# Transformer encoder with neighbourhood and dilated attention and Strassen-type feed-forward

A Trainium2 kernel in Tile, and a series of changes to it. Each change is traced through the code, then its result is given.

The kernel cuts every weight product into steps of four quarters. Each step loads a weight tile, `prep` splits it into a high and a low F32R part, and the quarters issue matmuls on TensorE into eight PSUM banks. In the feed-forward, `gemm_pair` treats pairs of k-tiles either as "s" steps with eight products or as "x" steps with seven products, most of them of sums; together the products go to banks "1" to "7" and "S". `begin` combines banks "1", "6", "7" and "5" into the tile `C` after the last "x" step, and `end` adds banks "2", "4", "S" and "3" in the last step, unless `split_end` is set. The order of issue is the order of the code, through `tc.manual_schedule()`, and Tile adds the semaphores and the slot waits.

## The inputs

The reference program's inputs, by name, type and shape:

~~~text
x: float32 [1, 256, 2048]
na_norm: float32 [2048]
na_wqkv: float32 [2048, 6144]
na_rpb: float32 [16, 15, 31]
na_wo: float32 [2048, 2048]
ffn0_norm: float32 [2048]
ffn0_w1: float32 [2048, 8192]
ffn0_w2: float32 [8192, 2048]
dil_norm: float32 [2048]
dil_wqkv: float32 [2048, 9216]
dil_wo: float32 [1024, 2048]
ffn1_norm: float32 [2048]
ffn1_w1: float32 [2048, 8192]
ffn1_w2: float32 [8192, 2048]
final_norm: float32 [2048]
~~~

## The kernel

This version passes the check below. Parts that the changes do not touch are left out, as marked.

~~~python
from contextlib import ExitStack
import concourse.bass as bass
import concourse.tile as tile
from concourse import mybir
from concourse.masks import make_identity
from concourse._compat import with_exitstack
F32 = mybir.dt.float32
F32R = mybir.dt.float32r
AF = mybir.ActivationFunctionType
ALU = mybir.AluOpType
AX = mybir.AxisListType
P = 128
T = 256
D = 2048
KT = D // P
NB = D // 512
HD = 128
DFF = 8192
EPS = 1e-6
SCALE = HD ** -0.5
GRID_W = 64
ROWS = T // GRID_W
RPB = 15 * 31
class Step:
    def __init__(self, kind, loads, quarters):
        self.kind = kind
        self.loads = loads
        self.quarters = quarters
        self.evac = []
        self.after = [[] for _ in range(4)]
        self.tasks = [[] for _ in range(4)]
        self.post = []
        self.hi, self.lo = [None] * 8, [None] * 8
@with_exitstack
def tile_encoder(ctx: ExitStack, tc: tile.TileContext, ins, out):
    nc = tc.nc
    const = ctx.enter_context(tc.tile_pool(name="const", bufs=1))
    xpool = ctx.enter_context(tc.tile_pool(name="xpool", bufs=4))
    opool = ctx.enter_context(tc.tile_pool(name="opool", bufs=4))
    wpool = ctx.enter_context(tc.tile_pool(name="wpool", bufs=3))
    hlpool = ctx.enter_context(tc.tile_pool(name="hlpool", bufs=4))
    small = ctx.enter_context(tc.tile_pool(name="small", bufs=4))
    psum = ctx.enter_context(tc.tile_pool(name="psum", bufs=1, space=bass.MemoryType.PSUM))
    ctx.enter_context(tc.manual_schedule())
    x = const.tile([P, 2, D], F32, name="x")
    ident = const.tile([P, P], F32, name="ident")
    make_identity(nc, ident)
    warm = const.tile([P, 1], F32, name="warm")
    nc.vector.memset(warm, 1.0)
    nc.scalar.sqrt(warm, warm)
    gT = const.tile([P, 4, KT], F32, name="gT")
    namask = const.tile([P, GRID_W], F32, name="namask")
    banks = psum.tile([P, 8, 512], F32, name="banks")
    class Part:
        pool = guard = None
        def begin(self, name):
            self.end()
            self.name = name
            self.guard = tc.tile_pool(name=name, bufs=1, reuse_waits="tile")
            self.pool = self.guard.__enter__()
        def end(self):
            if self.guard is not None:
                self.guard.__exit__(None, None, None)
                self.guard = None
    part = Part()
    part.begin("attention")
    def scratch(shape, name):
        if part.name[0] == "f":
            return part.pool.tile(shape, F32, name=name, tag="t", bufs=2)
        return part.pool.tile(shape, F32, name=name, tag="p", bufs=5)
    class Banks:
        pair, single = 2, 1
        spare, order = [], None
        def acc(self):
            self.pair, self.order = (self.pair + 1) % 3, None
            return banks[:, 2 * self.pair:2 * self.pair + 2, :]
        def misc(self):
            if steps[now["i"]].kind == "a":
                self.single = 1 - self.single
                n = 6 + self.single
            else:
                n = self.spare.pop(0)
            return banks[:, n, :].rearrange("p (a t) -> p a t", t=T)
    now = {"i": 0}
    ps = Banks()
    x_in = ins["x"].rearrange("(t p) d -> p t d", p=P)
    steps = []
    def load(i):
        if i >= len(steps):
            return
        s = steps[i]
        s.w = wpool.tile([P, 4, 512], F32, name="w", tag="w")
        if i:
            for src, lo, hi in s.loads:
                nc.sync.dma_start(s.w[:, lo:hi, :], src)
    def load_half(i, u):
        nc.sync.dma_start(steps[i].w[:, 2 * u:2 * u + 2, :], steps[i].loads[0][0][:, 2 * u:2 * u + 2, :])
    def subtract(engine, out, a, b):
        engine.tensor_tensor(out=out, in0=a, in1=b, op=ALU.subtract)
    def add(engine, out, a, b):
        engine.tensor_tensor(out=out, in0=a, in1=b, op=ALU.add)
    def two_parts(s, u):
        hi = hlpool.tile([P, 2, 512], F32R, name="wh", tag="wh")
        lo = hlpool.tile([P, 2, 512], F32R, name="wl", tag="wl")
        for a in range(2):
            s.hi[2 * u + a], s.lo[2 * u + a] = hi[:, a, :], lo[:, a, :]
        return hi, lo
    def prep(i, n):
        if i >= len(steps):
            return
        s = steps[i]
        if s.kind == "x":
            prep_x(s, n)
        elif n in (1, 3):
            u = n // 2
            if s.kind == "s":
# ... lines 117 to 119 left out
            if i == 0:
                for a in range(2):
                    split(hi[:, a], lo[:, a], part[:, a])
            else:
                split(hi, lo, part)
    def prep_x(s, n):
        w = s.w
        if n == 0:
            t = s.sums = part.pool.tile([P, 4, 512], F32, name="sums", tag="sums", bufs=1)
            add(nc.vector, t[:, 0:2, :], w[:, 1:3, :], w[:, 0, :].unsqueeze(1).to_broadcast([P, 2, 512]))
            add(nc.vector, t[:, 2, :], t[:, 1, :], w[:, 1, :])
            add(nc.vector, t[:, 3, :], t[:, 2, :], w[:, 3, :])
        elif n == 1:
            hi, lo = two_parts(s, 1)
            split(hi, lo, w[:, 2:4, :])
            s.hs = part.pool.tile([P, 4, 512], F32R, name="hs", tag="hs", bufs=2)
            nc.scalar.copy(s.hs, s.sums)
        elif n == 2:
            ls = part.pool.tile([P, 4, 512], F32R, name="ls", tag="ls", bufs=2)
            subtract(nc.vector, ls, s.sums, s.hs.bitcast(F32))
            for a in range(4):
                s.hi[4 + a], s.lo[4 + a] = s.hs[:, a, :], ls[:, a, :]
        else:
            hi, lo = two_parts(s, 0)
            split(hi[:, 1, :], lo[:, 1, :], w[:, 1, :])
    def block(w, k, c):
        return w[k, c // 512].rearrange("p (a n) -> p a n", n=512)
    def split(dst_hi, dst_lo, src):
        nc.scalar.copy(dst_hi, src)
        nc.vector.tensor_tensor(out=dst_lo, in0=src, in1=dst_hi.bitcast(F32), op=ALU.subtract)
    def three(o, left, right, start, stop):
        nc.tensor.matmul(o, left[0], right[0], start=start, stop=False)
        nc.tensor.matmul(o, left[0], right[1], start=False, stop=False)
        nc.tensor.matmul(o, left[1], right[0], start=False, stop=stop)
    def gemm_cols(w, col, xT, nk, done):
        acc = {}
        made = []
        for k in range(nk):
            def quarter(s, n, k=k):
                if k == 0:
                    if s is steps[0]:
                        n = (0, 2, 1, 3)[n]
                    if n % 2 == 0:
                        acc[n // 2] = ps.acc()
                    js, parts = range(n // 2 * 2, n // 2 * 2 + 2), range(n % 2 * 2, n % 2 * 2 + 2)
                else:
                    js, parts = range(4), (n,)
                for j in js:
                    o = acc[j // 2][:, j % 2, :]
                    cs = slice(j * P, (j + 1) * P)
                    for a in parts:
                        xt = xT[k][:, a]
                        first = k == 0 and a == 0
                        last = k == nk - 1 and a == 3
                        nc.tensor.matmul(o, s.hi[a][:, cs], xt.rearrange("p h t -> p (h t)"),
                                         start=first, stop=False)
                        nc.tensor.matmul(o[:, :T], s.lo[a][:, cs], xt[:, 0, :],
                                         start=False, stop=last)
            s = Step("a", [(block(w, k, col), 0, 4)], quarter)
            steps.append(s)
            made.append(s)
        for j in range(2):
            def ev(j=j):
                b = part.pool.tile([P, 2, T], F32, name="b", tag="b", bufs=2)
                nc.scalar.copy(b, acc[j][:, :, T:])
                z = part.pool.tile([P, 2, T], F32, name="z", tag="z", bufs=2)
                nc.vector.tensor_tensor(out=z, in0=acc[j][:, :, :T], in1=b, op=ALU.add)
                acc[("z", j)] = z
            made[-1].evac.append(ev)
        made[-1].post.append(lambda: done([acc[("z", j)] for j in range(2)]))
        return made
    def products(o, s, xt, a, ts_, start, stop):
        xh, xl = xt[:, a, 0, ts_], xt[:, a, 1, ts_]
        three(o, (xh, xl), (s.hi[a], s.lo[a]), start, stop)
    def gemm_rows(w, col, xT, ks, acc, first_k, last_k):
        made = []
        for k in ks:
            def quarter(s, a, k=k):
                if k == first_k and a == 0:
                    pair = ps.acc()
                    for tb in range(2):
                        acc[tb] = pair[:, tb, :]
                for tb in range(2):
                    products(acc[tb], s, xT[k], a, slice(tb * P, (tb + 1) * P),
                             k == first_k and a == 0, k == last_k and a == 3)
            s = Step("a", [(block(w, k, col), 0, 4)], quarter)
            steps.append(s)
            made.append(s)
        return made
    def sum_banks():
        if ps.order is None:
            l = ps.pair
            a, b = (l + 1) % 3, (l + 2) % 3
            ps.order = [2 * a, 2 * a + 1, 2 * b, 2 * b + 1, 6, 7, 2 * l, 2 * l + 1]
        order, ps.order = ps.order, ps.order[4:] + ps.order[:4]
        ps.spare = order[4:]
        return {q: order[n] for n, q in enumerate(("2", "4", "S", "3", "1", "6", "7", "5"))}
    STD = {(0, 0): "2", (0, 1): "3", (1, 0): "4", (1, 1): "S"}
    def gemm_pair(w, cp, A, sums_of, order, finish, split_end=False):
        made, q = [], {}
        first_x = [n for n, o in enumerate(order) if o[0] == "x"]
        touched = set()
        def left(pair, which):
            t, u = A[pair // 2], 2 * (pair % 2)
            if which in ("S2", "S3", "S4"):
                c = sums_of[pair]
                return [c[:, h, ("S3", "S2", "S4").index(which), :] for h in range(2)]
            a, ts_ = {"A11": (0, 0), "A12": (1, 0), "S1": (0, 1), "A21": (0, 1), "A22": (1, 1)}[which]
            return [t[:, u + a, h, ts_ * P:(ts_ + 1) * P] for h in range(2)]
        def product(bank, a, b, last):
            if not q:
                q.update({k: banks[:, n, :] for k, n in sum_banks().items()})
            three(q[bank], a, b, bank not in touched, last)
            touched.add(bank)
        X = (("1", "A11", 2), ("2", "A12", 3), ("6", "S2", 6), ("7", "S3", 4), ("5", "S1", 5), ("4", "A22", 7),
             ("3", "S4", 1))
        for n, (kind, pair) in enumerate(order):
            k, u = pair // 2, pair % 2
            loads = [(w[k, 2 * cp + c].rearrange("p (a n) -> p a n", n=512)[:, 2 * u:2 * u + 2, :],
                      2 - 2 * c, 4 - 2 * c) for c in (1, 0)]
            if kind == "x":
                def quarter(s, m, pair=pair, n=n):
                    for bank, a, b in X[2 * m:2 * m + 2]:
                        product(bank, left(pair, a), (s.hi[b], s.lo[b]), n == first_x[-1] and bank in "1567")
            else:
                def quarter(s, m, pair=pair, n=n):
                    tb, c = ((0, 0), (1, 0), (1, 1), (0, 1))[m]
                    for kk in range(2):
                        b = 2 * (1 - c) + kk
                        a = (("A11", "A12"), ("A21", "A22"))[tb][kk]
                        product(STD[tb, c], left(pair, a), (s.hi[b], s.lo[b]), n == len(order) - 1 and kk == 1)
            s = Step(kind, loads, quarter)
            s.even = pair % 2 == 0
            steps.append(s)
            made.append(s)
        if split_end:
            ends = made[-2:]
            for e, s in enumerate(ends):
                def quarter(s, m, e=e):
                    tb, m = m // 2, m % 2
                    pair = order[len(order) - 2 + m][1]
                    for kk in range(2):
                        b = 2 * (1 - e) + kk
                        a = (("A11", "A12"), ("A21", "A22"))[tb][kk]
                        product(STD[tb, e], left(pair, a), (ends[m].hi[b], ends[m].lo[b]), m == 1 and kk == 1)
                s.quarters = quarter
        def begin(m):
            if m == 0:
                C = q["C"] = part.pool.tile([P, 4, 512], F32, name="C", tag="C")
                nc.scalar.copy(C[:, 0, :], q["1"])
                q["U"] = scratch([P, 512], "U")
                subtract(nc.vector, q["U"], q["6"], C[:, 0, :])
            elif m == 1:
                subtract(nc.vector, q["C"][:, 2, :], q["U"], q["7"])
            elif m == 2:
                add(nc.vector, q["C"][:, 1, :], q["U"], q["5"])
            else:
                add(nc.vector, q["C"][:, 3, :], q["C"][:, 2, :], q["5"])
        def end(m):
            C = q["C"]
            if m == 0:
                add(nc.vector, C[:, 0, :], C[:, 0, :], q["2"])
            elif m == 1:
                subtract(nc.vector, C[:, 2, :], q["4"], C[:, 2, :])
            elif m == 2:
                add(nc.vector, C[:, 3, :], C[:, 3, :], q["S"])
            else:
                add(nc.vector, C[:, 1, :], C[:, 1, :], q["3"])
        s = made[first_x[-1] + 1]
        for m in range(4):
            s.after[m].append(lambda m=m: begin(m))
            if not split_end:
                made[-1].after[m].append(lambda m=m: end(m))
        finish(made, q)
        return made
    class Norm:
        def __init__(self, n, perm, pairs=()):
            self.n, self.perm = n, perm
            self.pairs, self.sums = pairs, {}
            self.xT = [None] * NB
            self.ss = small.tile([P, 2, NB], F32, name="ss", tag="ss", bufs=2)
        def squares(self, c):
            for tb in range(2):
                junk = scratch([P, 512], "junk")
                nc.scalar.activation(junk, x[:, tb, c * 512:(c + 1) * 512], AF.Square,
                                     accum_out=self.ss[:, tb, c:c + 1])
        def transposes(self, c, half):
            self.tp = ps.misc()
            for a in range(2):
                kt = 4 * c + 2 * half + a
                for tb in range(2):
                    nc.tensor.transpose(self.tp[:, a, tb * P:(tb + 1) * P], x[:, tb, kt * P:(kt + 1) * P], ident)
        def parts(self, c, half):
            if half == 0:
                self.xT[c] = xpool.tile([P, 4, 2, T], F32R, name="xT", tag="xT")
            xT = self.xT[c]
            if 2 * c + half in self.pairs:
                raw = scratch([P, 2, T], "gx")
                for a in range(2):
                    k = 4 * c + 2 * half + a
                    nc.scalar.activation(raw[:, a, :], self.tp[:, a, :], AF.Copy, scale=gT[:, self.n, k:k + 1])
                self.sums[2 * c + half] = part.pool.tile([P, 2, 3, P], F32R, name="xs", tag="xs", bufs=len(self.pairs))
                sums_and_parts(raw, xT, half, self.sums[2 * c + half])
                return
            for which, a in [(which, 2 * half + a) for which in ("hi", "lo") for a in range(2)]:
                src = self.tp[:, a % 2, :]
                hi, lo = xT[:, a, 0, :], xT[:, a, 1, :]
                if self.perm:
                    src = src.rearrange("p (j s r) -> p r s j", s=4, r=4)
# ... lines 329 to 331 left out
                if which == "hi":
                    nc.scalar.activation(hi, src, AF.Copy, scale=g)
                elif self.perm:
                    gx = scratch([P, T], "gx")
                    nc.vector.tensor_scalar(out=gx.rearrange("p (r s j) -> p r s j", s=4, r=4), in0=src,
                                            scalar1=g, scalar2=None, op0=ALU.mult)
                    nc.vector.tensor_tensor(out=xT[:, a, 1, :], in0=gx, in1=xT[:, a, 0, :].bitcast(F32),
                                            op=ALU.subtract)
                else:
                    nc.vector.scalar_tensor_tensor(out=lo, in0=src, scalar=g, in1=hi.bitcast(F32),
                                                   op0=ALU.mult, op1=ALU.subtract)
        def rstd(self):
            r = rsqrt_mean(self.ss)
            self.r = r
            self.rw = small.tile([P, 2, P], F32, name="rw", tag="rw", bufs=1)
            nc.vector.tensor_copy(self.rw, r.unsqueeze(2).to_broadcast([P, 2, P]))
        def rows(self):
            self.bc_ps = ps.misc()
            for tb in range(2):
                nc.tensor.matmul(self.bc_ps[:, 0, tb * P:(tb + 1) * P], self.rw[:, tb, :], ident,
                                 start=True, stop=True)
        def rows_out(self):
            self.bc = small.tile([P, T], F32, name="rbc", tag="rbc", bufs=1)
            src, dst = self.bc_ps[:, 0, :], self.bc
            if self.perm:
                src = src.rearrange("p (j s r) -> p r s j", s=4, r=4)
                dst = dst.rearrange("p (r s j) -> p r s j", s=4, r=4)
            nc.vector.tensor_copy(dst, src)
        def cols(self):
            self.r_ps = ps.misc()
            for tb in range(2):
                nc.tensor.matmul(self.r_ps[:, 0, 2 * tb:2 * tb + 2], self.bc[:, tb * P:(tb + 1) * P],
                                 ident[:, 0:2], start=True, stop=True)
        def cols_out(self):
            self.r = small.tile([P, 2], F32, name="rstd", tag="rstd", bufs=2)
            nc.vector.tensor_copy(self.r, self.r_ps[:, 0, 0:4].rearrange("p (t u) -> p t u", u=2)[:, :, 0])
    def sums_and_parts(raw, t, half, sums):
        c = scratch([P, 3, P], "c")
        a11, a21, a12, a22 = raw[:, 0, :P], raw[:, 0, P:], raw[:, 1, :P], raw[:, 1, P:]
        subtract(nc.vector, c[:, 0, :], a11, a21)
        subtract(nc.vector, a21, a21, a22)
        subtract(nc.vector, c[:, 1, :], a11, a21)
        subtract(nc.vector, c[:, 2, :], a12, c[:, 1, :])
        hi, lo = (t[:, 2 * half:2 * half + 2, h, :] for h in range(2))
        nc.scalar.copy(hi, raw)
        nc.scalar.copy(sums[:, 0], c)
        subtract(nc.vector, lo, raw, hi.bitcast(F32))
        subtract(nc.vector, sums[:, 1], c, sums[:, 0].bitcast(F32))
    def rsqrt_mean(ss):
        a = small.tile([P, 2], F32, name="ms", tag="ms", bufs=2)
        nc.vector.tensor_reduce(out=a, in_=ss, op=ALU.add, axis=AX.X)
        nc.vector.tensor_scalar(out=a, in0=a, scalar1=1.0 / D, scalar2=EPS, op0=ALU.mult, op1=ALU.add)
        r = small.tile([P, 2], F32, name="rstd", tag="rstd", bufs=2)
        nc.scalar.sqrt(r, a)
        nc.vector.reciprocal(r, r)
        u = small.tile([P, 2], F32, name="ru", tag="ru", bufs=2)
# ... lines 388 to 391 left out
        return r
    def add_rows(made, col_block, acc, norm, chunk_done):
        cs = slice(col_block * 512, (col_block + 1) * 512)
        for tb in range(2):
            made[-1].evac.append(lambda tb=tb: nc.vector.tensor_tensor(
                out=x[:, tb, cs], in0=x[:, tb, cs], in1=acc[tb], op=ALU.add))
        if norm is not None:
            made[-1].post.append(lambda: norm().squares(col_block))
        if chunk_done is not None:
            chunk_done(made[-1], col_block)
    later = []
    late = []
    def run_late():
        if late:
            late.pop(0)()
    fin = []
    def at(i, pe=None, post=None, quarter=1):
        later.append((i, pe, post, quarter))
    later_after = []
    def at_after(i, n, f):
        later_after.append((i, n, f))
    def pending_norm(get, bc):
        def chunk_done(step, c, delay=0):
            i = steps.index(step)
            for half in range(2):
                at(i + 1 + delay, lambda half=half: get().transposes(c, half), lambda half=half: get().parts(c, half),
                   quarter=1 + half)
            if c == NB - 1:
                at(i, None, lambda: get().rstd())
                if bc:
                    at(i + 2, lambda: get().rows(), lambda: get().rows_out())
                if get().perm:
                    at(i + 3, lambda: get().cols(), lambda: get().cols_out())
        return chunk_done
# ... lines 426 to 429 left out
    def split_v(acc, r):
        hi = part.pool.tile([P, 2, 512], F32R, name="v", tag="mid", bufs=9)
        lo = part.pool.tile([P, 2, 512], F32R, name="v", tag="mid", bufs=9)
        for tb in range(2):
            nc.scalar.activation(hi[:, tb, :], acc[tb], AF.Copy, scale=r[:, tb:tb + 1])
        for tb in range(2):
            nc.vector.scalar_tensor_tensor(out=lo[:, tb, :], in0=acc[tb], scalar=r[:, tb:tb + 1],
                                           in1=hi[:, tb, :].bitcast(F32), op0=ALU.mult, op1=ALU.subtract)
        return hi, lo
    class NaHeads:
        def __init__(self, c):
            self.c = c
        def load_bias(self, h):
            if h == 0:
                pool, tag = ((opool, "o"), (part.pool, "bias"))[self.c % 2]
                self.bias = pool.tile([P, 4, 6, GRID_W], F32, name="bias", tag=tag)
            for e in range(2):
                nc.sync.dma_start(self.bias[e * GRID_W:(e + 1) * GRID_W, h],
                                  bass.AP(rpb.tensor, (self.c * 4 + h) * RPB + (5 - e) * 31 - 48,
                                          [[1, GRID_W], [31, 6], [1, GRID_W]]))
        def mask_bias(self):
            v = self.bias.rearrange("p h o c -> p (h o) c")
            nc.vector.tensor_tensor(out=v, in0=v, in1=namask.unsqueeze(1).to_broadcast([P, 24, GRID_W]),
                                    op=ALU.add)
        def qk(self, which):
            t = [part.pool.tile([P, 4, T], F32R, name="qk", tag="mid", bufs=9) for _ in range(2)]
            setattr(self, which, t)
            scale = SCALE if which == "q" else 1.0
            def done(zs):
                for z in zs:
                    nc.vector.scalar_tensor_tensor(
                        out=z, in0=z, scalar=scale, in1=n0.bc.unsqueeze(1).to_broadcast([P, 2, T]),
                        op0=ALU.mult, op1=ALU.mult)
                for j, z in enumerate(zs):
                    split(t[0][:, 2 * j:2 * j + 2, :], t[1][:, 2 * j:2 * j + 2, :], z)
            return done
        def v_out(self, acc):
            self.v = split_v(acc, n0.r)
        def s1_pe(self, h):
            s = ps.misc()
            self.s = s
            for tb in range(2):
                three(s[:, tb, :], [q[:, h, tb * P:(tb + 1) * P] for q in self.q],
                      [k[:, h, :] for k in self.k], True, True)
        def s1_post(self, h):
            p = part.pool.tile([P, 2, T], F32, name="p", tag="p", bufs=5)
            for tb in range(2):
                nc.vector.tensor_tensor(out=p[:, tb, :].rearrange("p (r c) -> p r c", c=GRID_W),
                                        in0=self.s[:, tb, :].rearrange("p (r c) -> p r c", c=GRID_W),
                                        in1=self.bias[:, h, 2 - 2 * tb:6 - 2 * tb, ::-1], op=ALU.add)
            softmax(p)
            setattr(self, f"p{h}", p)
        def s2_pe(self, h):
            pt = ps.misc()
            self.pt = pt
            p = getattr(self, f"p{h}")
            for kt in range(2):
                for tb in range(2):
                    nc.tensor.transpose(pt[:, kt, tb * P:(tb + 1) * P], p[:, tb, kt * P:(kt + 1) * P], ident)
        def s2_post(self, h):
            t = [part.pool.tile([P, 2, T], F32R, name="pT", tag="p", bufs=5) for _ in range(2)]
            split(t[0], t[1], self.pt)
            setattr(self, f"pT{h}", t)
        def s3_pe(self, h):
            o = ps.misc()
            self.o = o
            pT = getattr(self, f"pT{h}")
            for kt in range(2):
                three(o[:, 0, :], [v[:, kt, h * P:(h + 1) * P] for v in self.v], [t[:, kt, :] for t in pT],
                      kt == 0, kt == 1)
        def s3_post(self, h):
            if na_oT[self.c] is None:
                na_oT[self.c] = opool.tile([P, 4, 2, T], F32R, name="oT", tag="o")
            t = na_oT[self.c]
            split(t[:, h, 0, :], t[:, h, 1, :], self.o[:, 0, :])
    def softmax(p):
        m = small.tile([P, 2], F32, name="m", tag="m")
        nc.vector.tensor_reduce(out=m, in_=p, op=ALU.max, axis=AX.X, negate=True)
        z = small.tile([P, 2], F32, name="sum", tag="sum")
# ... lines 509 to 516 left out
    NA_TASKS = ("s1", 0), ("s1", 1), ("s2", 0), ("s1", 2), ("s3", 0), ("s2", 1), ("s1", 3), ("s3", 1), \
        ("s2", 2), ("s3", 2), ("s2", 3), ("s3", 3)
    for c in range(4):
        H = NaHeads(c)
        H.done = {}
        for n, which in enumerate("qk"):
            made = gemm_cols(wqkv, n * D + c * 512, n0.xT, 4, lambda zs, H=H, which=which: H.done[which](zs))
            made[-1].evac.insert(0, lambda H=H, which=which: H.done.__setitem__(which, H.qk(which)))
        i = steps.index(made[0])
        for h in range(4):
            at(i + h, None, lambda H=H, h=h: H.load_bias(h))
        acc = {}
        made = gemm_rows(wqkv, 2 * D + c * 512, n0.xT, range(4), acc, 0, 3)
        made[-1].evac.append(lambda H=H, acc=acc: H.v_out(acc))
        i = steps.index(made[0])
        at(i, None, H.mask_bias)
        for n, (task, h) in enumerate(NA_TASKS):
            at(i + 1 + n, lambda H=H, h=h, task=task: getattr(H, task + "_pe")(h),
               lambda H=H, h=h, task=task: getattr(H, task + "_post")(h))
    def out_rows(w, xT, nk, norm, chunk_done, order):
        accs = [{} for _ in range(NB)]
        for c, k in order:
            made = gemm_rows(w, c * 512, xT, [k], accs[c], 0, nk - 1)
            if k == nk - 1:
                add_rows(made, c, accs[c], norm, chunk_done)
    def begin_norm(n, perm, pairs=()):
        norms[n] = Norm(n, perm, pairs)
        return pending_norm(lambda: norms[n], n == 2)
    FF_PAIRS = (3, 5)
    FF_ORDER = [("x" if k in FF_PAIRS else "s", k) for k in range(8)]
    FF_LAST = [FF_ORDER[k] for k in (0, 1, 3, 2, 5, 4, 6, 7)]
    parts = {len(steps) + 9: "feed-forward"}
    out_rows(ins["na_wo"], na_oT, 4, lambda: norms[1], begin_norm(1, False, FF_PAIRS),
             [(c, k) for c in range(3) for k in range(3)] + [(c, 3) for c in range(3)] + [(3, k) for k in range(4)])
    def ffn(norm, w1, w2, next_norm, next_done):
        for g in range(4):
            hT, sums = [None] * 4, {}
            def hidden(made, q, cp, hT=hT, sums=sums):
                i = steps.index(made[-1]) + 1
                def squared_relu(tb, n):
                    c = q["C"][:, 2 * tb + n, :]
                    nc.scalar.activation(c, c, AF.Relu, scale=norm.r[:, tb:tb + 1])
                    nc.scalar.activation(c, c, AF.Square)
                for m, (tb, n) in enumerate(((0, 0), (1, 0), (1, 1), (0, 1))):
                    at_after(i, m, lambda tb=tb, n=n: squared_relu(tb, n))
                for r in range(4):
                    held = {}
                    def pe(r=r, held=held):
                        held["t"] = t = ps.misc()
                        for a in range(2):
                            f = 2 * r + a
                            for tb in range(2):
                                nc.tensor.transpose(t[:, a, tb * P:(tb + 1) * P],
                                                    q["C"][:, 2 * tb + f // 4, f % 4 * P:(f % 4 + 1) * P], ident)
                    def post(r=r, held=held):
                        c, half, pair = 2 * cp + r // 2, r % 2, 4 * cp + r
                        if half == 0:
                            hT[c] = opool.tile([P, 4, 2, T], F32R, name="hT", tag="o")
                        if pair in FF_PAIRS:
                            raw = scratch([P, 2, T], "h")
                            nc.scalar.copy(raw, held["t"])
                            sums[pair] = part.pool.tile([P, 2, 3, P], F32R, name="hs", tag="hsum", bufs=len(FF_PAIRS))
                            sums_and_parts(raw, hT[c], half, sums[pair])
                        else:
                            to = hT[c][:, 2 * half:2 * half + 2]
                            split(to[:, :, 0, :], to[:, :, 1, :], held["t"])
                    at(i + 1 + r // 2, pe, post, quarter=r % 2 * 2)
            for cp in range(2):
                gemm_pair(w1, 2 * g + cp, norm.xT, norm.sums, FF_ORDER, lambda made, q, cp=cp: hidden(made, q, cp))
            w2g = w2[4 * g:4 * (g + 1)]
            last = g == 3
            def residual(made, q, cp):
                if last and next_norm() in fin and cp == 1:
                    def early():
                        add(nc.vector, x[:, 0, D // 2:], x[:, 0, D // 2:], both(q, 0))
                        subtract(nc.vector, x[:, 1, D // 2:D - 512], x[:, 1, D // 2:D - 512], q["C"][:, 2, :])
                        add(nc.vector, x[:, 1, D - 512:], x[:, 1, D - 512:], q["C"][:, 3, :])
                    made[-3].evac.append(early)
                    for tb in range(2):
                        made[-2].evac.append(lambda tb=tb: add(
                            nc.vector, x[:, tb, D // 2:D - 512], x[:, tb, D // 2:D - 512], q[STD[tb, 0]]))
                    made[-2].post.append(lambda: fin[0].squares(NB - 2))
                    made[-1].after[1].append(lambda: fin[0].finish(0, q["3"]))
                    made[-1].after[3].append(lambda: fin[0].finish(1, q["S"]))
                    return
                def rows(tb):
                    to = x[:, tb, cp * 1024:(cp + 1) * 1024]
                    add(nc.vector, to, to, both(q, tb))
                made[-1].evac.append(lambda: rows(1))
                made[-1].evac.append(lambda: rows(0))
                if last:
                    for c in (2 * cp, 2 * cp + 1):
                        made[-1].post.append(lambda c=c: next_norm().squares(c))
                        if next_done is not None:
                            next_done(made[-1], c, c % 2)
            def both(q, tb):
                return q["C"][:, 2 * tb:2 * tb + 2, :].rearrange("p a n -> p (a n)")
            for cp in range(2):
                end = last and next_norm() in fin and cp == 1
                gemm_pair(w2g, cp, hT, sums, FF_LAST if end else FF_ORDER,
                          lambda made, q, cp=cp: residual(made, q, cp), split_end=end)
    ffn(norms[1], ins["ffn0_w1"], ins["ffn0_w2"], lambda: norms[2], begin_norm(2, True))
    parts[len(steps)] = "attention"
    n2 = norms[2]
    dil_oT = [None] * 2
    rope = {}
    def load_rope():
        for name in ("rope_c", "rope_s"):
            rope[name] = part.pool.tile([32, T], F32, name=name)
            nc.scalar.dma_start(rope[name], ins[name])
    def make_rope():
        dm = part.pool.tile([P, 2, 512], F32, name="dmask", tag="mid", bufs=9)
        nc.scalar.dma_start(dm, ins["dmask"].rearrange("p (t k) -> p t k", t=2))
        rope["mask"] = dm
        for which, scale in (("q", SCALE), ("k", 1.0)):
            a = part.pool.tile([P, T], F32, name="ra", tag="ra" + which)
            b = part.pool.tile([32, T], F32, name="rb", tag="rb" + which)
# ... lines 634 to 637 left out
    SWAP = [(i + 16) % 32 for i in range(32)]
    class DilHeads:
        def __init__(self, hh):
            self.hh = hh
            self.q, self.k, self.v, self.sc = {}, {}, {}, {}
        def qk(self, which, g):
            dt = F32R if g == 0 else F32
            t = [part.pool.tile([P, 4, T], dt, name="qk", tag="mid", bufs=9) for _ in range(2 if g == 0 else 1)]
            getattr(self, which)[g] = t
            a, b = rope[which]
            def turn(j, z):
                o = z if g == 0 else t[0][:, 2 * j:2 * j + 2, :]
                sh = part.pool.tile([32, 2, T], F32, name="sh", tag="p", bufs=5)
                nc.vector.stream_shuffle(sh, z[:32], SWAP)
                nc.vector.tensor_tensor(out=sh, in0=sh, in1=b.unsqueeze(1).to_broadcast([32, 2, T]), op=ALU.mult)
                nc.vector.tensor_tensor(out=o, in0=z, in1=a.unsqueeze(1).to_broadcast([P, 2, T]), op=ALU.mult)
                nc.vector.tensor_tensor(out=o[:32], in0=o[:32], in1=sh, op=ALU.add)
            def parts(j, z):
                if g == 0:
                    split(t[0][:, 2 * j:2 * j + 2, :], t[1][:, 2 * j:2 * j + 2, :], z)
            def done(zs):
                late.append(lambda: turn(0, zs[0]))
                late.append(lambda: [turn(1, zs[1]), parts(0, zs[0])])
                late.append(lambda: parts(1, zs[1]))
            return done
        def v_out(self, g, acc):
            if g == 0:
                self.v[g] = split_v(acc, n2.r)
                return
            t = part.pool.tile([P, 2, 512], F32, name="v", tag="mid", bufs=9)
            self.v[g] = t
            for tb in range(2):
                nc.scalar.activation(t[:, tb, :], acc[tb], AF.Copy, scale=n2.r[:, tb:tb + 1])
        def s1_pe(self, h, g):
            s = ps.misc()
            self.s = s
            n = T if g == 0 else P
            for tb in range(2):
                blk = slice(tb * P, (tb + 1) * P)
                keys = slice(0, T) if g == 0 else blk
                q, k = [t[:, h, blk] for t in self.q[g]], [t[:, h, keys] for t in self.k[g]]
                if g == 0:
                    three(s[:, tb, :], q, k, True, True)
                else:
                    nc.tensor.matmul(s[:, tb, :n], q[0], k[0], start=True, stop=True)
        def s1_post(self, h, g):
            if h % 2 == 0 and g == 0:
                self.sc[h // 2] = opool.tile([P, 2, 2, 512], F32, name="sc", tag="o")
            p = self.sc[h // 2][:, h % 2]
            ks = (slice(0, 256), slice(256, 384), slice(384, 512))[g]
            n = T if g == 0 else P
            nc.vector.tensor_tensor(out=p[:, :, ks], in0=self.s[:, :, :n], in1=rope["mask"][:, :, ks], op=ALU.add)
            if g == 2:
                softmax(p)
# ... lines 692 to 700 left out
        def s2_post(self, h):
            pT = part.pool.tile([P, 4, T], F32R, name="dpT", tag="mid", bufs=9)
            hi, lo = pT[:, 0:2, :], pT[:, 2:4, :]
            t = part.pool.tile([P, 2, T], F32, name="dpTd", tag="p", bufs=5)
            split(hi, lo, self.pt[0])
            nc.scalar.copy(t, self.pt[1])
            setattr(self, f"pT{h}", (hi, lo, t))
# ... lines 708 to 719 left out
        def s3_post(self, h):
            if dil_oT[self.hh] is None:
                dil_oT[self.hh] = opool.tile([P, 4, 2, T], F32R, name="oT", tag="o")
            t = dil_oT[self.hh]
            src = self.o[:, 0, :].rearrange("p (r s j) -> p j s r", r=4, s=4)
            hi = t[:, h, 0, :].rearrange("p (j s r) -> p j s r", r=4, s=4)
            lo = t[:, h, 1, :].rearrange("p (j s r) -> p j s r", r=4, s=4)
            nc.scalar.copy(hi, src)
            nc.vector.tensor_tensor(out=lo, in0=src, in1=hi.bitcast(F32), op=ALU.subtract)
# ... lines 729 to 731 left out
    for hh in range(2):
        H = DilHeads(hh)
# ... lines 734 to 755 left out
    class Final:
        perm = False
        def __init__(self):
            self.ss = small.tile([P, 2, NB], F32, name="ss", tag="ss", bufs=2)
            self.part = small.tile([P, 2], F32, name="part", tag="part", bufs=1)
            self.o_v = out.rearrange("(t p) d -> p t d", p=P)
        def load(self):
            self.g = xpool.tile([P, D], F32, name="gf", tag="xT")
            nc.scalar.dma_start(self.g, ins["final_norm"].to_broadcast([P, D]))
        def halve(self):
            nc.vector.tensor_scalar(out=self.g, in0=self.g, scalar1=-0.5, scalar2=None, op0=ALU.mult)
        def square(self, c, tb):
            cs = slice(c * 512, (c + 1) * 512)
            junk = scratch([P, 512], "junk")
            nc.scalar.activation(junk, x[:, tb, cs], AF.Square, accum_out=self.ss[:, tb, c:c + 1])
        def times_gain(self, c, tb):
            cs = slice(c * 512, (c + 1) * 512)
            nc.vector.tensor_tensor(out=x[:, tb, cs], in0=x[:, tb, cs], in1=self.g[:, cs], op=ALU.mult)
        def squares(self, c):
            for tb in range(2):
                self.square(c, tb)
                self.times_gain(c, tb)
            if c == NB - 2:
                nc.vector.tensor_reduce(out=self.part, in_=self.ss[:, :, :NB - 1], op=ALU.add, axis=AX.X)
                nc.vector.tensor_scalar(out=self.part, in0=self.part, scalar1=1.0 / D, scalar2=EPS,
                                        op0=ALU.mult, op1=ALU.add)
        def finish(self, tb, acc):
            cs = slice((NB - 1) * 512, D)
            nc.vector.tensor_tensor(out=x[:, tb, cs], in0=x[:, tb, cs], in1=acc, op=ALU.add)
            self.square(NB - 1, tb)
            ms = small.tile([P, 1], F32, name="fms", tag="fms", bufs=2)
            nc.vector.tensor_scalar(out=ms, in0=self.ss[:, tb, NB - 1:], scalar1=1.0 / D,
                                    scalar2=self.part[:, tb:tb + 1], op0=ALU.mult, op1=ALU.add)
            r = small.tile([P, 1], F32, name="fr", tag="fr", bufs=2)
            nc.scalar.sqrt(r, ms)
            nc.vector.reciprocal(r, r)
            u = small.tile([P, 1], F32, name="fu", tag="fu", bufs=2)
            nc.vector.scalar_tensor_tensor(out=u, in0=r, scalar=ms, in1=r, op0=ALU.mult, op1=ALU.mult)
            nc.vector.scalar_tensor_tensor(out=r, in0=u, scalar=-3.0, in1=r, op0=ALU.add, op1=ALU.mult)
            for c in range(NB):
                cs = slice(c * 512, (c + 1) * 512)
                if c == 0:
                    nc.vector.tensor_scalar(out=x[:, tb, cs], in0=x[:, tb, cs], scalar1=r, scalar2=None,
                                            op0=ALU.mult)
                elif c == NB - 1:
                    nc.vector.scalar_tensor_tensor(out=x[:, tb, cs], in0=x[:, tb, cs], scalar=r, in1=self.g[:, cs],
                                                   op0=ALU.mult, op1=ALU.mult)
                else:
                    nc.scalar.activation(x[:, tb, cs], x[:, tb, cs], AF.Copy, scale=r)
                nc.sync.dma_start(self.o_v[:, tb, cs], x[:, tb, cs])
# ... lines 806 to 814 left out
    for i, n, f in later_after:
        steps[i].after[n].append(f)
    def load_x(begin, end):
        nc.sync.dma_start(x[:, :, begin:end], x_in[:, :, begin:end])
    nc.scalar.dma_start(gT, ins["gains"].rearrange("p (n k) -> p n k", k=KT))
# ... lines 820 to 877 left out
_WEIGHTS = ["na_wqkv", "na_wo", "ffn0_w1", "ffn0_w2", "dil_wqkv", "dil_wo", "ffn1_w1", "ffn1_w2"]
# ... lines 879 to 904 left out
def kernel(**inputs):
# ... lines 906 to 921 left out
    ins = {
        name: nc.dram_tensor(f"in_{name}_dram", a.shape, mybir.dt.from_np(a.dtype), kind="ExternalInput").ap()
        for name, a in data.items()
    }
    out = nc.dram_tensor("out_0_dram", (T, D), F32, kind="ExternalOutput").ap()
# ... lines 927 to 931 left out
~~~

## The check

Each version is built for the chip and then run in the instruction-level simulator with its race detector on. The run must end, and the outputs must be finite and agree with the reference within bounds. A version can fail by a data race (a PSUM bank conflict among them), a semaphore race, a deadlock, NaN or inf, wrong values, a read of memory that it has not written, or a refusal by the build. The simulator fills memory that was never written with NaN and refuses most reads of bytes that still belong to an earlier tile. Tile gives a tile its slot at its first write; tiles of one tag take their slots in the order in which the code first writes them, while other ready work may be reordered; a deadlock over slots is found when the kernel is built.

## Change 1, to the kernel above

~~~diff
--- before.py
+++ after.py
@@ -542,9 +542,9 @@
     def begin_norm(n, perm, pairs=()):
         norms[n] = Norm(n, perm, pairs)
         return pending_norm(lambda: norms[n], n == 2)
-    FF_PAIRS = (3, 5)
-    FF_ORDER = [("x" if k in FF_PAIRS else "s", k) for k in range(8)]
-    FF_LAST = [FF_ORDER[k] for k in (0, 1, 3, 2, 5, 4, 6, 7)]
+    def ff_order(pairs, order=range(8)):
+        return [("x" if k in pairs else "s", k) for k in order]
+    FF_PAIRS, FF_PAIRS2 = (3, 5), (3, 5, 6)
     parts = {len(steps) + 9: "feed-forward"}
     out_rows(ins["na_wo"], na_oT, 4, lambda: norms[1], begin_norm(1, False, FF_PAIRS),
              [(c, k) for c in range(3) for k in range(3)] + [(c, 3) for c in range(3)] + [(3, k) for k in range(4)])
@@ -572,17 +572,17 @@
                         c, half, pair = 2 * cp + r // 2, r % 2, 4 * cp + r
                         if half == 0:
                             hT[c] = opool.tile([P, 4, 2, T], F32R, name="hT", tag="o")
-                        if pair in FF_PAIRS:
+                        if pair in FF_PAIRS2:
                             raw = scratch([P, 2, T], "h")
                             nc.scalar.copy(raw, held["t"])
-                            sums[pair] = part.pool.tile([P, 2, 3, P], F32R, name="hs", tag="hsum", bufs=len(FF_PAIRS))
+                            sums[pair] = part.pool.tile([P, 2, 3, P], F32R, name="hs", tag="hsum", bufs=len(FF_PAIRS2))
                             sums_and_parts(raw, hT[c], half, sums[pair])
                         else:
                             to = hT[c][:, 2 * half:2 * half + 2]
                             split(to[:, :, 0, :], to[:, :, 1, :], held["t"])
                     at(i + 1 + r // 2, pe, post, quarter=r % 2 * 2)
             for cp in range(2):
-                gemm_pair(w1, 2 * g + cp, norm.xT, norm.sums, FF_ORDER, lambda made, q, cp=cp: hidden(made, q, cp))
+                gemm_pair(w1, 2 * g + cp, norm.xT, norm.sums, ff_order(FF_PAIRS), lambda made, q, cp=cp: hidden(made, q, cp))
             w2g = w2[4 * g:4 * (g + 1)]
             last = g == 3
             def residual(made, q, cp):
@@ -613,7 +613,8 @@
                 return q["C"][:, 2 * tb:2 * tb + 2, :].rearrange("p a n -> p (a n)")
             for cp in range(2):
                 end = last and next_norm() in fin and cp == 1
-                gemm_pair(w2g, cp, hT, sums, FF_LAST if end else FF_ORDER,
+                order = (0, 3, 1, 5, 6, 2, 4, 7) if end else (0, 3, 1, 5, 2, 6, 4, 7) if cp and not last else range(8)
+                gemm_pair(w2g, cp, hT, sums, ff_order(FF_PAIRS2, order),
                           lambda made, q, cp=cp: residual(made, q, cp), split_end=end)
     ffn(norms[1], ins["ffn0_w1"], ins["ffn0_w2"], lambda: norms[2], begin_norm(2, True))
     parts[len(steps)] = "attention"
~~~

The change makes pair 6 a third "x" pair for the `w2` products, through `FF_PAIRS2`, gives `hsum` a third slot, and sets new step orders. Two things are to be checked: whether `begin(3)` has written `C[:, 3, :]` before `end(2)` reads it when the last "x" step is `made[-2]`, and whether every `sums[pair]` tile is written before `left` reads it under each new order.

Every `cp == 0` pair of `w2` takes `range(8)`, which with `FF_PAIRS2` puts "x" steps at positions 3, 5 and 6. Then `s = made[first_x[-1] + 1]` is `made[7]`, the same step as `made[-1]`. The loop appends `begin(m)` and then `end(m)` to one list, so quarter 2 holds `begin(2)`, `end(2)` and quarter 3 holds `begin(3)`, `end(3)`. `end(2)` adds `q["S"]` to `C[:, 3, :]`, whose writer `begin(3)` comes a quarter later. Tag "C" has one slot, so those bytes still belong to the preceding pair's `C`, and the read is refused. A second fault lies behind it: `begin(3)` would read `C[:, 2, :]` after `end(1)` has replaced it.

`hidden` writes `sums[3]` during the second `w1` pair, and `sums[5]` and `sums[6]` at positions 1 and 2 of the `cp == 0` pair. They are first read at positions 3, 5 and 6. The other orders serve `cp == 1` only, a whole pair later. That place holds; the unwritten part of `C` ends the run.

Verdict: it reads memory that it has not written, or goes out of bounds.

Result: the version read memory that it had not written, or went out of bounds.

~~~text
RuntimeError: Attempt to read data for sbuf tensor C_4492 (id: 686) accessed memory that's potentially conflicting with
  - C_4097 (line 268, id: 622)
~~~

## Change 2, to the kernel above

This one passes the check and is taken as given; a later change starts from it.

~~~diff
--- before.py
+++ after.py
@@ -287,7 +287,7 @@
                 add(nc.vector, C[:, 1, :], C[:, 1, :], q["3"])
         s = made[first_x[-1] + 1]
         for m in range(4):
-            s.after[m].append(lambda m=m: begin(m))
+            s.after[0 if s is made[-1] else m].append(lambda m=m: begin(m))
             if not split_end:
                 made[-1].after[m].append(lambda m=m: end(m))
         finish(made, q)
~~~

## Change 3, to the kernel above

~~~diff
--- before.py
+++ after.py
@@ -231,8 +231,8 @@
                 q.update({k: banks[:, n, :] for k, n in sum_banks().items()})
             three(q[bank], a, b, bank not in touched, last)
             touched.add(bank)
-        X = (("1", "A11", 2), ("2", "A12", 3), ("6", "S2", 6), ("7", "S3", 4), ("5", "S1", 5), ("4", "A22", 7),
-             ("3", "S4", 1))
+        X = (("1", "A11", 2), ("2", "A12", 3), ("6", "S2", 6), ("7", "S3", 4), ("4", "A22", 0), ("3", "S4", 1),
+             ("5", "S1", 5))
         for n, (kind, pair) in enumerate(order):
             k, u = pair // 2, pair % 2
             loads = [(w[k, 2 * cp + c].rearrange("p (a n) -> p a n", n=512)[:, 2 * u:2 * u + 2, :],
~~~

The change moves the product for bank "5" to the end of `X` and gives bank "4" the right operand 0 instead of 7. Two things are to be checked: whether the product of "A22" with operand 0 is the term that `q["4"]` needs, and whether `prep_x` writes `s.hi[0]` and `s.lo[0]` of an "x" step before `product` reads them.

The loads put the c = 1 blocks in `w[:, 0:2, :]` and the c = 0 blocks in `w[:, 2:4, :]`; call the four parts b12, b22, b11, b21. `begin(1)` leaves U − 7 in `C[:, 2, :]`, which is a22(b11+b12+b22) − a21·b11, and `end(1)` forms `q["4"]` minus that. With operand 7, the sum of all four parts, a21·b11 + a22·b21 remains. Operand 0 is b12 alone, so a22·b21 is missing: the term is wrong.

At `n == 3`, `two_parts(s, 0)` points `s.hi[0]` and `s.lo[0]` at half 0 of fresh `wh` and `wl` tiles. The next line, `split(hi[:, 1, :], lo[:, 1, :], w[:, 1, :])`, writes half 1 only, and no other line writes half 0 for an "x" step. Quarter 2 now opens with ("4", "A22", 0), whose first matmul takes `s.hi[0]`. The tag `wh` has four slots, all used by the attention steps before, so those bytes belong to an earlier tile. The simulator refuses this read during the first "x" step, before any wrong sum reaches the comparison.

Verdict: it reads memory that it has not written, or goes out of bounds.

Result: the version read memory that it had not written, or went out of bounds.

~~~text
RuntimeError: Attempt to read data for sbuf tensor wh_3597 (id: 543) accessed memory that's potentially conflicting with
  - wh_3485 (line 103, id: 523)
~~~

## Change 4, on top of change 2

~~~diff
--- before.py
+++ after.py
@@ -542,9 +542,9 @@
     def begin_norm(n, perm, pairs=()):
         norms[n] = Norm(n, perm, pairs)
         return pending_norm(lambda: norms[n], n == 2)
-    FF_PAIRS = (3, 5)
-    FF_ORDER = [("x" if k in FF_PAIRS else "s", k) for k in range(8)]
-    FF_LAST = [FF_ORDER[k] for k in (0, 1, 3, 2, 5, 4, 6, 7)]
+    def ff_order(pairs, order=range(8)):
+        return [("x" if k in pairs else "s", k) for k in order]
+    FF_PAIRS, FF_PAIRS2 = (3, 5), (3, 5, 6)
     parts = {len(steps) + 9: "feed-forward"}
     out_rows(ins["na_wo"], na_oT, 4, lambda: norms[1], begin_norm(1, False, FF_PAIRS),
              [(c, k) for c in range(3) for k in range(3)] + [(c, 3) for c in range(3)] + [(3, k) for k in range(4)])
@@ -572,17 +572,17 @@
                         c, half, pair = 2 * cp + r // 2, r % 2, 4 * cp + r
                         if half == 0:
                             hT[c] = opool.tile([P, 4, 2, T], F32R, name="hT", tag="o")
-                        if pair in FF_PAIRS:
+                        if pair in FF_PAIRS2:
                             raw = scratch([P, 2, T], "h")
                             nc.scalar.copy(raw, held["t"])
-                            sums[pair] = part.pool.tile([P, 2, 3, P], F32R, name="hs", tag="hsum", bufs=len(FF_PAIRS))
+                            sums[pair] = part.pool.tile([P, 2, 3, P], F32R, name="hs", tag="hsum", bufs=len(FF_PAIRS2))
                             sums_and_parts(raw, hT[c], half, sums[pair])
                         else:
                             to = hT[c][:, 2 * half:2 * half + 2]
                             split(to[:, :, 0, :], to[:, :, 1, :], held["t"])
                     at(i + 1 + r // 2, pe, post, quarter=r % 2 * 2)
             for cp in range(2):
-                gemm_pair(w1, 2 * g + cp, norm.xT, norm.sums, FF_ORDER, lambda made, q, cp=cp: hidden(made, q, cp))
+                gemm_pair(w1, 2 * g + cp, norm.xT, norm.sums, ff_order(FF_PAIRS), lambda made, q, cp=cp: hidden(made, q, cp))
             w2g = w2[4 * g:4 * (g + 1)]
             last = g == 3
             def residual(made, q, cp):
@@ -613,7 +613,8 @@
                 return q["C"][:, 2 * tb:2 * tb + 2, :].rearrange("p a n -> p (a n)")
             for cp in range(2):
                 end = last and next_norm() in fin and cp == 1
-                gemm_pair(w2g, cp, hT, sums, FF_LAST if end else FF_ORDER,
+                order = (0, 3, 1, 5, 6, 2, 4, 7) if end else (0, 3, 1, 5, 2, 6, 4, 7) if cp and not last else range(8)
+                gemm_pair(w2g, cp, hT, sums, ff_order(FF_PAIRS2, order),
                           lambda made, q, cp=cp: residual(made, q, cp), split_end=end)
     ffn(norms[1], ins["ffn0_w1"], ins["ffn0_w2"], lambda: norms[2], begin_norm(2, True))
     parts[len(steps)] = "attention"
~~~

The change makes pair 6 a third "x" pair for the `w2` products, through `FF_PAIRS2`, gives `hsum` a third slot, and sets new step orders. Two things are to be checked: whether an "x" step at position 1 finds its banks clear of transposes taken through `misc`, and whether every `begin` has written its part of `C` before `end` uses it when `s is made[-1]`.

Only `cp == 1` takes an order with an "x" step at position 1. The four groups of transposes of `hidden` go to `i + 1 + r // 2`, so those of the second `w1` pair fall at positions 1 and 2 of the `cp == 0` pair, whose first "x" step is at 3. `residual` calls `next_done` only under `last`; then `cp == 1` has `range(8)`, or `end`, where the next norm is a `Final` without a `transposes` method. No transposes meet the early "x" step. Its banks "1", "6", "7", "5" are the preceding pair's "2", "4", "S", "3", through `ps.order[4:] + ps.order[:4]`, and `end` read those in that pair's last step.

Under `range(8)` the last "x" step is position 6, so `s` is `made[7]`. Its `after[0]` becomes `begin(0)`, `end(0)`, `begin(1)`, `begin(2)`, `begin(3)`, while `end(1)` to `end(3)` stay in quarters 1 to 3. All four parts of `C` exist after quarter 0, `end(0)` touches only `C[:, 0, :]`, and `begin(3)` reads `C[:, 2, :]` before `end(1)`. Banks "1567" closed at position 6, and "2" closes in quarter 0.

Verdict: it passes the check.

Result: the version passed the check.

## Change 5, to the kernel above

~~~diff
--- before.py
+++ after.py
@@ -231,8 +231,8 @@
                 q.update({k: banks[:, n, :] for k, n in sum_banks().items()})
             three(q[bank], a, b, bank not in touched, last)
             touched.add(bank)
-        X = (("1", "A11", 2), ("2", "A12", 3), ("6", "S2", 6), ("7", "S3", 4), ("5", "S1", 5), ("4", "A22", 7),
-             ("3", "S4", 1))
+        X = (("1", "A11", 2), ("2", "A12", 3), ("6", "S2", 6), ("7", "S3", 4), ("4", "A22", 7), ("3", "S4", 1),
+             ("5", "S1", 5))
         for n, (kind, pair) in enumerate(order):
             k, u = pair // 2, pair % 2
             loads = [(w[k, 2 * cp + c].rearrange("p (a n) -> p a n", n=512)[:, 2 * u:2 * u + 2, :],
~~~

The change reorders `X` so that the products for banks "4" and "3" come before the product for bank "5", with all operands kept. Two things are to be checked: whether the closing product into `q["5"]` is issued before `begin(2)` reads that bank, and whether `s.hi[1]`, `s.lo[1]` and the operands at index 7 are written before the quarters that now use them.

Quarter m issues `X[2 * m:2 * m + 2]`, so quarter 2 now issues banks "4" and "3", and quarter 3 the single product into "5". At `n == first_x[-1]` the flag for a bank in "1567" is true, so this product carries the stop and closes the group. `begin(2)` sits in `s.after[2]` with `s = made[first_x[-1] + 1]`, one step later. The read therefore follows a closed group, and Tile makes VectorE wait for that matmul.

Index 7 is set at `n == 2` by the loop over `range(4)` that also sets 4 and 6. Quarter 1 uses 6 and 4, so 7 exists by quarter 2, where bank "4" stood before. `s.hi[1]` and `s.lo[1]` come from the call with `n == 3`. An "s" step reads parts 2 and 3 in quarter 0 and parts 0 and 1 in quarter 2, so both its calls, `n` 1 and 3, precede quarter 2. An "x" step is prepared through the same `prep(i, n)`, so its part 1 is there too. Each bank receives the same products as before.

Verdict: it passes the check.

Result: the version passed the check.
